# A change to a kernel

A Trainium2 kernel in Tile. Each change is traced through the code before it is run; then its result is given, and at the end why.

## The inputs

From the reference program:

~~~python
D_MODEL = 1024
BATCH = 1
SEQ = 512
DEPTH = 2
N_MIXERS = 2
N_META = 16
EXPAND = 2
E_POOL = EXPAND * D_MODEL
POOL_WINDOWS = (2, 4, 8, 16)
N_POOL_GROUPS = len(POOL_WINDOWS)
POOL_GROUP_DIM = E_POOL // N_POOL_GROUPS
E_HGRN = EXPAND * D_MODEL
HGRN_HEAD_DIM = 128
N_HGRN_HEADS = E_HGRN // HGRN_HEAD_DIM
CHUNK = 64
PAD_FRONT = (-N_META) % CHUNK
N_POOL_LAYERS = (DEPTH + 1) // 2
N_HGRN_LAYERS = DEPTH // 2
EPS = 1e-6
DEPTH_2 = 1
MLA_HEADS = 8
MLA_Q_RANK = 384
MLA_KV_RANK = 256
MLA_NOPE_DIM = 64
MLA_ROPE_DIM = 32
MLA_V_DIM = 64
MLA_QK_DIM = MLA_NOPE_DIM + MLA_ROPE_DIM
FOX_HEADS = 8
FOX_HEAD_DIM = 64
FOX_WIDTH = FOX_HEADS * FOX_HEAD_DIM
MIX_WIDTH = MLA_HEADS * MLA_V_DIM + FOX_WIDTH
ROPE_THETA = 10000.0
BLOCK_Q = 128
IN_SPLITS = (MLA_Q_RANK, MLA_KV_RANK, MLA_ROPE_DIM, FOX_WIDTH, FOX_WIDTH, FOX_WIDTH, FOX_HEADS)
IN_WIDTH = sum(IN_SPLITS)
PEER_HEADS = 8
N_KEYS = 128
N_EXPERTS = N_KEYS * N_KEYS
PEER_QDIM = 256
PEER_HALF = PEER_QDIM // 2
def setup_inputs(seed=0):
    out = dict(first_inputs(seed))
    for name, value in second_inputs(seed + 1).items():
        if name != "x":
            out[name + "_2"] = value
    return out
def setup_inputs(seed=0):
    import zlib
    import numpy as np
    out = dict(_drawn_inputs(seed))
    spreads = {}
    factors = {'b_ada_2': 5.865,
     'norm1_g_2': 8.0,
     'mla_qa_g_2': 8.0,
     'mla_kva_g_2': 8.0,
     'mla_q_g_2': 8.0,
     'mla_k_g_2': 8.0,
     'fox_q_g_2': 8.0,
     'fox_k_g_2': 8.0,
     'norm2_g_2': 6.728}
    for name, (base, spread) in spreads.items():
        noise = np.random.default_rng([zlib.crc32(name.encode()), seed]).standard_normal(out[name].shape)
        drawn = base * np.exp(spread * noise) if base else spread * noise
        out[name] = __import__('jax').numpy.asarray(drawn.astype(out[name].dtype))
    for name, factor in factors.items():
        out[name] = (out[name] * factor).astype(out[name].dtype)
    return out
~~~

## The kernel

This version passes the check below. Parts that the changes do not touch are left out, as marked.

~~~python
from contextlib import ExitStack
import numpy as np
import concourse.bass as bass
import concourse.tile as tile
from concourse import mybir
from concourse._compat import with_exitstack
F32 = mybir.dt.float32
F32R = mybir.dt.float32r
BF = mybir.dt.bfloat16
I32 = mybir.dt.int32
U32 = mybir.dt.uint32
AF = mybir.ActivationFunctionType
ALU = mybir.AluOpType
AX = mybir.AxisListType
PSUM = bass.MemoryType.PSUM
D = 1024
KD = D // 128
T = 512
NM = 16
TT = T + NM
# ... lines 21 to 26 stand in the diff
    norm_w0=8, norm_w1=8, pool_scale=16, lb0=16, lb1=16, o_norm=16, final_w=8, c=8,
    b_ada=48, g1=8, g2=8, qa_g=3, kva_g=2,
)
VOFF = {}
_o = 0
for _k, _n in VECS.items():
    VOFF[_k] = _o
    _o += _n
NVEC = _o
class K:
    pass
def pieces(n):
    return [(0, n - 256), (n - 256, n)]
def w_pools(s, ctx, raw, hl):
    if raw:
        s.wraw = ctx.enter_context(s.tc.tile_pool(name="wraw", reuse_waits="tile", bufs=raw))
    if hl:
        s.whl = ctx.enter_context(s.tc.tile_pool(name="whl", reuse_waits="tile", bufs=hl))
def fetch_w(s, src):
    raw = s.wraw.tile([128, 2048], F32, name="wraw")[:, :src.shape[-1]]
    s.nc.sync.dma_start(out=raw, in_=src)
    return raw
def split_w(s, raw, gran=1024):
    out = []
    for j in range(0, raw.shape[-1], gran):
        a = raw[:, j:j + gran]
        hi, lo = s.gran()
        s.nc.scalar.activation(hi[:, :gran], a, AF.Copy)
        split_lo(s, lo[:, :gran], a, hi[:, :gran])
        out.append((hi, lo))
    return out
def load_w(s, src, gran=1024):
    return split_w(s, fetch_w(s, src), gran)
def split_lo(s, lo, a, hi):
    s.nlo += 1
    eng = s.nc.gpsimd if s.lo_pool[s.nlo % len(s.lo_pool)] else s.nc.vector
    ins = eng.tensor_tensor(lo, a, hi.bitcast(F32), op=ALU.subtract)
    if eng is s.nc.gpsimd:
        s.last_pool = ins
def mm3(s, ps, wh, wl, xh, xl, start, stop):
    nc = s.nc
# ... lines 68 to 81 stand in the diff
        add_sq(s, acc, x[:, k, :], k, pool, tags[1 + k % (len(tags) - 1)], bufs)
    return acc
def token_chunks(n):
    out, t0 = [], 0
    if n % 128:
        out.append((0, n % 128))
        t0 = n % 128
    while t0 < n:
        out.append((t0, t0 + 128))
        t0 += 128
    return out
def bcast_rows(s, dst, r, chunks):
    nc = s.nc
    for g in range(0, len(chunks), 4):
        pb = s.ms.tile([128, 512], F32, name="ms")
        o = 0
        for c in range(g, min(g + 4, len(chunks))):
            a, b = chunks[c]
            nc.tensor.transpose(pb[:, o:o + b - a], r[:b - a, c:c + 1].to_broadcast([b - a, 128]), s.ident[:b - a, :b - a])
            o += b - a
        a0 = chunks[g][0]
        nc.scalar.activation(dst[:, a0:a0 + o], pb[:, :o], AF.Copy)
def rms_cols(s, acc, n, pool, nk=KD):
    nc = s.nc
    chunks = token_chunks(n)
    m = len(chunks)
    ps = s.ms.tile([128, 512], F32, name="ms")
    r = pool.tile([128, 8], F32, name="rms_r", bufs=1)
    nc.gpsimd.memset(r, 1.0)
    for c in reversed(range(m)):
        a, b = chunks[c]
        nc.tensor.matmul(ps[:b - a, c:c + 1], acc[:, a:b], s.ones[:, 0:1], start=True, stop=True)
    for c, (a, b) in enumerate(chunks):
        if c == 0 or c == 1 and chunks[0][1] < 128:
            w = 1 if b - a < 128 else m - c
# ... lines 117 to 125 stand in the diff
def split_k(s, hi, lo, x, col):
    s.nc.scalar.activation(hi, x, AF.Copy, scale=col)
    s.nc.vector.scalar_tensor_tensor(lo, x, col, hi.bitcast(F32), op0=ALU.mult, op1=ALU.subtract)
def mod_begin(s, p):
    nc = s.nc
    s.csil = p.tile([128, D], F32, name="csil")
    c = s.d["c_row"]
    nc.gpsimd.dma_start(out=s.csil, in_=bass.AP(tensor=c.tensor, offset=c.offset, ap=[[0, 128], [1, D]]))
    nc.scalar.activation(s.csil, s.csil, AF.Silu)
    s.mod_pool = p
def mod_part(s, j):
    nc = s.nc
    raw = s.mod_pool.tile([128, D], F32, name="mraw", bufs=2)
    nc.gpsimd.dma_start(out=raw, in_=s.d["w_ada"][j])
    return nc.vector.scalar_tensor_tensor(raw, raw, 1.0, s.csil, op0=ALU.mult, op1=ALU.mult, accum_out=s.mod[:, j:j + 1])
def mod_end(s):
    s.nc.vector.tensor_tensor(s.mod, s.mod, s.vec("b_ada"), op=ALU.add)
def rope_tables(s, p):
# ... lines 144 to 153 left out
    nc.vector.tensor_scalar(n, a, float(1.0 / (2.0 * np.pi)), magic, op0=ALU.mult, op1=ALU.add)
    nc.vector.tensor_scalar(n, n, magic, None, op0=ALU.subtract)
    c1 = 6.28125
    c2 = float(np.float32(np.round((2 * np.pi - c1) * 2.0 ** 21) / 2.0 ** 21))
    c3 = float(2 * np.pi - c1 - c2)
    for cc in (c1, c2, c3):
        nc.vector.scalar_tensor_tensor(a, n, -cc, a, op0=ALU.mult, op1=ALU.add)
    nc.vector.tensor_scalar(a, a, 3.1415925, -3.1415925, op0=ALU.min, op1=ALU.max)
    nc.scalar.activation(s.sin, a, AF.Sin)
    nc.scalar.activation(n, a, AF.Sin, scale=0.5)
    nc.vector.tensor_tensor(n, n, n, op=ALU.mult)
    nc.vector.tensor_scalar(s.cos, n, -2.0, 1.0, op0=ALU.mult, op1=ALU.add)
def hn_tiles(s, ctx):
    ph = ctx.enter_context(s.tc.tile_pool(name="hn", reuse_waits="tile", bufs=1))
    hi = ph.tile([128, KD, TT], F32R, name="hn_hi")
    lo = ph.tile([128, KD, TT], F32R, name="hn_lo")
    return hi, lo, ph.tile([128, TT], F32, name="R")
def pool_layer(s):
    nc, tc, h = s.nc, s.tc, s.h
    with ExitStack() as ctx:
        hctx = ExitStack()
# ... lines 175 to 184 stand in the diff
        sc = p.tile([128, 4, PADN + TT], F32, name="sc")
        for z in (sa, sb, sc):
            nc.gpsimd.memset(z[:, :, 0:PADN], 0.0)
        uh = p.tile([128, 4, TT], F32R, name="uh")
        ul = p.tile([128, 4, TT], F32R, name="ul")
        sg = p.tile([128, 4, TT], F32, name="sg")
        state = {}
        mi = iter(range(48))
        def mods(ins, n=1):
            with tc.issue_after(ins.ins):
                for _ in range(n):
                    j = next(mi, None) if hasattr(s, "csil") else None
                    if j is not None:
                        mod_part(s, j)
        def proj(src, evac):
            for j in range(2):
                w = pre.pop() if pre else load_w(s, src[j])
                for mm in range(2):
                    m = 2 * j + mm
                    for a, b in pieces(TT):
                        ps = s.pj.tile([128, 512], F32, name="pj")
                        for k in range(8):
                            wh, wl = w[k // 4]
                            c0 = (k % 4) * 256 + mm * 128
                            mm3(s, ps[:, :b - a], wh[:, c0:c0 + 128], wl[:, c0:c0 + 128], hi[:, k, a:b], lo[:, k, a:b], k == 0, k == 7)
                        ins = evac(m, a, b, ps[:, :b - a])
                    mods(ins)
        def v_stage(g):
            w = WINDOWS[g]
            def evac(m, a, b, ps):
                ins = nc.vector.tensor_tensor(sa[:, m, PADN + a:PADN + b], ps, R[:, a:b], op=ALU.mult)
                if b == TT:
                    ins = windows(m)
                return ins
            def windows(m):
                cur, nxt = sa, sb
                d = 1
                while d < w:
                    eng = nc.gpsimd if d >= 4 else nc.vector
                    eng.tensor_tensor(nxt[:, m, PADN:], cur[:, m, PADN:], cur[:, m, PADN - d:PADN - d + TT], op=ALU.add)
                    cur, nxt = nxt, (sc if nxt is sb else sb)
                    d *= 2
                nc.vector.tensor_tensor(cur[:, m, PADN:PADN + 16], cur[:, m, PADN:PADN + 16], s.corr[:, g * 16:(g + 1) * 16], op=ALU.mult)
                u = p.tile([128, TT], F32, name="u", bufs=2)
# ... lines 229 to 231 left out
            proj([s.d["pool_w_v"][2 * g + j] for j in range(2)], evac)
        def gate_stage(g):
            def evac(m, a, b, ps):
                x = p.tile([128, 272], F32, name="xg", bufs=2)[:, :b - a]
                ins = nc.vector.tensor_tensor(x, ps, R[:, a:b], op=ALU.mult)
# ... lines 237 to 239 left out
        def grp_stage(g):
            w = load_w(s, s.d["pool_w_grp"][g])
            yh = p.tile([128, 4, TT], F32R, name="yh", bufs=1)
            yl = p.tile([128, 4, TT], F32R, name="yl", bufs=1)
            for m in range(4):
                y = p.tile([128, TT], F32, name="y", bufs=2)
                for a, b in pieces(TT):
# ... lines 247 to 252 left out
                    nc.vector.scalar_tensor_tensor(y[:, a:b], ps[:, :b - a], s.vec("pool_scale")[:, f:f + 1], sg[:, m, a:b], op0=ALU.mult, op1=ALU.mult)
# ... lines 254 to 256 left out
        def out_stage(g):
            yh, yl = state.pop(g)
            srcs = [(j, s.d["pool_w_out"][2 * g + j]) for j in range(2)]
            if g < len(WINDOWS) - 1:
                out_proj(s, srcs, yh, yl, 0, pieces(TT))
# ... lines 262 to 264 left out
            s.hn = nhi, nlo, _ = hn_tiles(s, s.hctx)
            acc = p.tile([128, 272], F32, name="y", bufs=2)
            A, B = pieces(TT)
            def after(k, piece):
                if piece == 1:
                    x = h[:, k, A[0]:A[1]]
                    split_k(s, nhi[:, k, A[0]:A[1]], nlo[:, k, A[0]:A[1]], x, s.vec("norm_w1")[:, k:k + 1])
                    add_sq(s, acc, x, k, p, "u", 2)
            out_proj(s, srcs, yh, yl, 0, (A, B), by_piece=True, after=after)
            s.hn_r = rms_cols(s, acc, A[1] - A[0], s.const)
        G = len(WINDOWS)
        v_stage(0)
        pm = ctx.enter_context(tc.tile_pool(name="p1m", reuse_waits="tile", bufs=1, side="right"))
# ... lines 278 to 290 left out
def hgrn_layer(s):
    nc, tc, h = s.nc, s.tc, s.h
    with ExitStack() as ctx:
        hctx = s.hctx
        hi, lo, R = s.hn
        p = ctx.enter_context(tc.tile_pool(name="p2", reuse_waits="tile", bufs=1, side="right"))
        w2 = ctx.enter_context(tc.tile_pool(name="p2w", reuse_waits="tile", bufs=2, side="right"))
        A, B = pieces(TT)
        rr = {0: s.hn_r}
        xb = h[:, :, B[0]:B[1]]
        scaled_split(s, hi[:, :, B[0]:B[1]], lo[:, :, B[0]:B[1]], xb, s.vec("norm_w1"))
        acc = sum_sq(s, xb, B[1] - B[0], w2, ("k", "s1"), KD, 2)
        lb = p.tile([128, 6, 16], F32, name="lb")
        l0, l1 = s.vec("lb0"), s.vec("lb1")
# ... lines 305 to 308 left out
        nc.vector.tensor_tensor(lb[:, 3], lb[:, 1], lb[:, 2], op=ALU.add)
# ... lines 310 to 312 left out
        nc.vector.tensor_tensor(lb[:, 3], lb[:, 1], lb[:, 2], op=ALU.add)
        nc.vector.tensor_tensor(lb[:, 4], lb[:, 3], lb[:, 1], op=ALU.subtract)
        nc.vector.tensor_scalar(lb[:, 5], lb[:, 4], -1.0, 1.0, op0=ALU.mult, op1=ALU.add)
# ... lines 316 to 321 left out
        cmask = p.tile([128, TT], F32, name="cmask")
# ... lines 323 to 331 left out
        def proj(w, j, lo_t, after=None):
            res = []
            rng = [(NM, TT)] if lo_t else pieces(TT)
            for a, b in rng:
                ps = s.pj.tile([128, 512], F32, name="pj")
                for k in range(8):
                    wh, wl = w[k // 4]
                    c0 = (k % 4) * 256 + j * 128
                    mm3(s, ps[:, :b - a], wh[:, c0:c0 + 128], wl[:, c0:c0 + 128], hi[:, k, a:b], lo[:, k, a:b], k == 0, k == 7)
# ... lines 341 to 344 left out
        def evac(dst, off, pss):
            for a, b, ps in pss:
                nc.vector.tensor_tensor(dst[:, a - off:b - off], ps, R[:, a:b], op=ALU.mult)
        wq = {}
        def load(hd, c):
            wq[hd, c] = load_w(s, s.d["hgrn_w"][hd, c] if hd < HG else s.d["hgrn_w_out"][2 * (HG // 4 - 2) + c])
        def stage_a1(hd):
# ... lines 352 to 355 left out
            if hd == 0:
                def first():
                    bcast_rows(s, R[:, A[0]:A[1]], *rr[0])
                    rr[1] = rms_cols(s, acc, B[1] - B[0], p)
                after = [first, lambda: None, lambda: bcast_rows(s, R[:, B[0]:B[1]], *rr[1])]
            xf = p.tile([128, TT], F32, name="xf")
# ... lines 362 to 366 left out
            x["s1"] = w2.tile([128, TT], F32, name="s1")
            x["k"] = w2.tile([128, TT], F32, name="k")
# ... lines 369 to 371 left out
            sq = p.tile([128, T], F32, name="sq")
            nc.scalar.activation(sq, xq, AF.Sigmoid)
            nc.vector.scalar_tensor_tensor(x["q"], xq, oml[:, hd:hd + 1], sq, op0=ALU.mult, op1=ALU.mult)
            nc.vector.tensor_scalar(x["s1"], x["s1"], 2.0611536e-9, None, op0=ALU.max)
            st[hd] = x
        def stage_a2(hd):
# ... lines 378 to 380 left out
            xi = p.tile([128, TT], F32, name="xi")
# ... lines 382 to 392 left out
            sgm = p.tile([128, T], F32, name="sq")
            nc.scalar.activation(sgm, xg, AF.Sigmoid)
            nc.vector.scalar_tensor_tensor(x["sg"], xg, s.vec("o_norm")[:, hd:hd + 1], sgm, op0=ALU.mult, op1=ALU.mult)
        def blk(ap, B):
            return ap.rearrange("p (n b) -> p n b", b=B)
        def stage_b1(hd):
# ... lines 399 to 403 left out
            b = p.tile([128, TT], F32, name="b")
            nc.vector.tensor_tensor_scan(b, cmask, g, 0.0, op0=ALU.mult, op1=ALU.add)
# ... lines 406 to 440 left out
            Ke = p.tile([128, TT], F32, name="Ke")
# ... lines 442 to 464 left out
            for c in range(3):
                nc.vector.scalar_tensor_tensor(S[:, c + 1], S[:, c], eb[:, c * 128 + 127:c * 128 + 128], pS[:, (c + 1) * 128:(c + 2) * 128], op0=ALU.mult, op1=ALU.add)
# ... lines 467 to 487 left out
        def b2_start(hd):
# ... lines 489 to 499 left out
            nc.vector.tensor_scalar(ss, ss, 1.0 / 128, EPS, op0=ALU.mult, op1=ALU.add)
# ... lines 501 to 504 left out
        def b2_end(hd):
# ... lines 506 to 510 left out
            y = p.tile([128, T], F32, name="sq")
# ... lines 512 to 523 left out
        def out_tail(ks, a, b):
            yh, yl = ys[HG // 4 - 1]
            for j in range(2):
                for mm in range(4):
# ... lines 528 to 533 left out
                    nc.vector.tensor_tensor(h[:, m, NM + a:NM + b], h[:, m, NM + a:NM + b], ps, op=ALU.add)
# ... lines 535 to 556 left out
        for j in range(2):
            tails.append(load_w(s, s.d["hgrn_w_out"][2 * (HG // 4 - 1) + j]))
# ... lines 559 to 565 left out
        sq = [w2.tile([128, 2, T // 2], F32, name=n) for n in ("d", "d", "q", "q")]
        final_squares(s, *H0, [t[:, e] for t in sq for e in range(2)])
# ... lines 568 to 570 left out
def out_proj(s, srcs, yh, yl, off, rngs, pre=None, by_piece=False, after=None):
    nc = s.nc
    def piece(w, m, a, b):
# ... lines 574 to 578 left out
        nc.vector.tensor_tensor(s.h[:, m, off + a:off + b], s.h[:, m, off + a:off + b], ps[:, :b - a], op=ALU.add)
    if by_piece:
        ws = [(j, load_w(s, src)) for j, src in srcs]
# ... lines 582 to 587 left out
    for j, src in srcs:
        w = pre.pop() if pre else load_w(s, src)
# ... lines 590 to 596 left out
def attn_layer(s):
# ... lines 598 to 600 left out
    with ExitStack() as ctx:
        w_pools(s, ctx, 2, 3)
        p = ctx.enter_context(tc.tile_pool(name="p4", reuse_waits="tile", bufs=1))
        pa = s.slabs.enter_context(tc.tile_pool(name="p4a", reuse_waits="tile", bufs=1, side="right"))
        def slab(dt):
            return pa.tile([128, 2, T], dt, name="act", bufs=NSLAB)
        act = [slab(F32R) for _ in range(KD)]
        gf = pa.tile([128, 8], F32, name="gf")
        nc.vector.scalar_tensor_tensor(gf, sc1, 1.0, s.vec("g1"), op0=ALU.add, op1=ALU.mult)
        nc.vector.tensor_tensor(gf, gf, s.vec("final_w"), op=ALU.mult)
        def scales(half):
            o = half * 256
            bcast_rows(s, Rs[:, 1], s.fr[:, half, 1], [(o, o + 128), (o + 128, o + 256)])
            bcast_rows(s, Rs[:, 0], s.fr[:, half, 0], [(o, o + 128), (o + 128, o + 256)])
        def hmod(half):
            ts = slice(half * 256, half * 256 + 256)
            for k in range(KD):
# ... lines 618 to 620 left out
                nc.vector.scalar_tensor_tensor(act[k][:, 1, ts], tmp, sh1[:, k:k + 1], act[k][:, 0, ts].bitcast(F32), op0=ALU.add, op1=ALU.subtract)
# ... lines 622 to 626 left out
        gc = p.tile([128, 4], F32, name="gc")
        nc.gpsimd.dma_start(out=gc, in_=s.d["gcols"])
        b_f = rows[:, 64:72]
        sq_, sf_ = 96 ** -0.5, 0.125
        nc.vector.tensor_scalar(gc[0:64, 0:1], gc[0:64, 0:1], sq_, None, op0=ALU.mult)
        nc.vector.tensor_scalar(gc[0:64, 2:3], gc[0:64, 2:3], sf_, None, op0=ALU.mult)
# ... lines 633 to 648 left out
        def tm_proj(srcs, n, act, nk, per, tt=range(4)):
            pss = {t: s.pj.tile([128, 512], F32, name="pj") for t in tt}
            k = 0
            for src in srcs:
                for wh, wl in load_w(s, src, per * n):
                    for kk in range(per):
                        for t in tt:
# ... lines 656 to 661 left out
                            nc.tensor.matmul(o, al[:, ts], h_, start=False, stop=(k == nk - 1))
# ... lines 663 to 667 left out
        def inv_rms(ss, n, cols):
            nc.vector.tensor_scalar(ss, ss, 1.0 / n, EPS, op0=ALU.mult, op1=ALU.add)
            nc.gpsimd.tensor_tensor(ss, ss, s.mhalf[:, :cols], op=ALU.pow)
        def head_scale(raw, dh):
# ... lines 672 to 674 left out
            nc.vector.tensor_reduce(ss, nr[:, :, :dh], axis=AX.X, op=ALU.add)
# ... lines 676 to 678 left out
        def transposes(src, dh, t, dst, g):
            for half in range(2):
# ... lines 681 to 683 left out
                for e in range(2):
                    o = dst[2 * half + e][:dh, :, t * 128:(t + 1) * 128]
# ... lines 686 to 694 left out
        def fox_norm(raw, t, g, dst, last):
            nr = head_scale(raw, 64)
            if last is None:
# ... lines 698 to 700 left out
            transposes(nr, 65, t, dst, g)
        def mla_norm(raw, t, qk, dst, g):
            nr = head_scale(raw, 96)
            a, b = nr[:, :, 64:80], nr[:, :, 80:96]
            tab = [bc(rope[:, qk, j, t], [128, 8, 16], 1) for j in range(4)]
            rt = p.tile([128, 4, 8, 16], F32, name="rt")
            nc.vector.tensor_tensor(rt[:, 0], a, tab[0], op=ALU.mult)
            nc.gpsimd.tensor_tensor(rt[:, 1], b, tab[1], op=ALU.mult)
            nc.vector.tensor_tensor(rt[:, 2], b, tab[2], op=ALU.mult)
            nc.gpsimd.tensor_tensor(rt[:, 3], a, tab[3], op=ALU.mult)
            nc.vector.tensor_tensor(a, rt[:, 0], rt[:, 1], op=ALU.subtract)
            nc.vector.tensor_tensor(b, rt[:, 2], rt[:, 3], op=ALU.add)
            transposes(nr, 96, t, dst, g)
        def c_norm(craw, off, w, nt, gvec, dst):
            ss = p.tile([128, 4], F32, name="css", bufs=2)
            for t in range(4):
                sq = p.tile([128, 8, 96], F32, name="nrm", bufs=2)
                nc.scalar.activation(sq.rearrange("p a b -> p (a b)")[:, :w], craw[t][:, off:off + w], AF.Square, accum_out=ss[:, t:t + 1])
# ... lines 719 to 721 left out
            for f in range(nt):
# ... lines 723 to 725 left out
                nc.scalar.activation(dst[:, f, 0], pt, AF.Copy, scale=gvec[:, f:f + 1])
                nc.vector.scalar_tensor_tensor(dst[:, f, 1], pt, gvec[:, f:f + 1], dst[:, f, 0].bitcast(F32), op0=ALU.mult, op1=ALU.subtract)
        def forget_gates():
# ... lines 729 to 732 left out
            nc.scalar.activation(za, za, AF.Ln, bias=s.ones[:, 0:1])
# ... lines 734 to 736 left out
            for c in range(4):
                for b in range(c + 1):
                    nc.tensor.matmul(pf[:, c * 8:(c + 1) * 8], s.cc("tri") if b == c else s.ones, lf[:, b], start=(b == 0), stop=(b == c))
# ... lines 740 to 782 left out
        def stream(units, extra, lead=1):
            q = []
            for n in range(len(units) + lead):
# ... lines 786 to 788 left out
                if n >= lead:
                    attend(*q[n - lead])
                    q[n - lead] = None
                    if n - lead in extra:
                        extra[n - lead]()
        craw = [new_raw() for _ in range(4)]
# ... lines 795 to 797 left out
        for half in range(2):
            tt = (2 * half, 2 * half + 1)
            pss = tm_proj([s.d["w_in_c"][j] for j in range(2)], 296, act_h, 8, 2, tt)
            for t in tt:
                nc.scalar.activation(craw[t][:, :256], pss[t][:, :256], AF.Copy)
                nc.vector.tensor_copy(kpe[:, t], pss[t][:, 256:288])
                nc.vector.tensor_tensor(fl[:, t], pss[t][:, 288:296], b_f, op=ALU.add)
# ... lines 805 to 812 left out
        for k in range(KD):
            nc.vector.scalar_tensor_tensor(x[:, k], x[:, k], s.vec("final_w")[:, k:k + 1], Rs[:, 0], op0=ALU.mult, op1=ALU.mult)
        c_norm(craw, 0, 256, 2, s.vec("kva_g"), ckT)
# ... lines 816 to 818 left out
        c_norm(craw, 256, 384, 3, s.vec("qa_g"), cqT)
        raws = [fox_raw(pss[t]) for t in range(4)]
        pss = tm_proj([s.d["w_in_f"][1, j] for j in range(2)], 512, act_h, 8, 2)
        fq = [slab(F32) for _ in range(4)]
        for t in range(4):
            fox_norm(raws[t], t, gc[:, 2:3], fq, None)
        raws = [fox_raw(pss[t]) for t in range(4)]
        pss = tm_proj([s.d["w_in_f"][2, j] for j in range(2)], 512, act_h, 8, 2)
        fk = [slab(F32) for _ in range(4)]
        for t in range(4):
            fox_norm(raws[t], t, gc[:, 3:4], fk, fneg[:, t])
        for t in range(4):
            nc.scalar.activation(Vb[:, t].rearrange("p a b -> p (a b)"), pss[t], AF.Copy)
        def mla_q_proj():
            raw = [new_raw().rearrange("p (a b) -> p a b", a=8) for _ in range(4)]
            for half in range(2):
                pss = tm_proj([s.d["w_uq"][half]], 384, lambda k: (cqT[:, k, 0], cqT[:, k, 1]), 3, 1)
                for t in range(4):
                    nc.scalar.activation(raw[t][:, 4 * half:4 * half + 4].rearrange("p a b -> p (a b)"), pss[t][:, :384], AF.Copy)
            return raw
        def mla_k_proj():
            raw = [new_raw().rearrange("p (a b) -> p a b", a=8) for _ in range(4)]
            for half in range(2):
                pss = tm_proj([s.d["w_ukv"][half]], 512, lambda k: (ckT[:, k, 0], ckT[:, k, 1]), 2, 1)
                for t in range(4):
                    pv = pss[t].rearrange("p (h e) -> p h e", h=4)
                    nc.scalar.activation(raw[t][:, 4 * half:4 * half + 4, :64], pv[:, :, :64], AF.Copy)
                    nc.vector.tensor_copy(Va[:, t, 4 * half:4 * half + 4], pv[:, :, 64:])
            for t in range(4):
                nc.gpsimd.tensor_copy(raw[t][:, :, 64:96], bc(kpe[:, t], [128, 8, 32], 1))
            return raw
        extra = {}
        raw_q = mla_q_proj()
        mq = [slab(F32) for _ in range(4)]
# ... lines 853 to 859 stand in the diff
        extra[9] = k_start
        for t in range(4):
            extra[14 + 4 * t] = lambda t=t: mla_norm(st["raw"][t], t, 1, mk, gc[:, 1:2])
        stream([(fq, fk, Vb, 65, h, i, 4) for h in range(8) for i in range(4)], extra)
        stream([(mq, mk, Va, 96, h, i, 0) for h in range(8) for i in range(4)], {})
        s.oT = oT
def final_squares(s, a, b, sq):
    s.sq = sq
    for k in range(KD):
        s.nc.scalar.activation(sq[k], s.h[:, k, NM + a:NM + b], AF.Square)
def final_stats(s, half):
    nc = s.nc
    ps = s.ms.tile([128, 512], F32, name="ms")
    for k in range(KD):
        for c in range(2):
            nc.tensor.matmul(ps[:, 2 * c:2 * c + 2], s.sq[k][:, c * 128:(c + 1) * 128], s.of[:, k], start=(k + c == 0), stop=(k == KD - 1 and c == 1), skip_group_check=True)
    pv = ps[:, 0:4].rearrange("p (c two) -> p two c", two=2)
    r, t = s.fr[:, half], s.fr[:, half, 2]
    nc.vector.tensor_scalar(r[:, 0], pv[:, 0], 1.0 / D, EPS, op0=ALU.mult, op1=ALU.add)
    nc.vector.reciprocal(t, r[:, 0])
    nc.vector.tensor_tensor(t, t, pv[:, 1], op=ALU.mult)
    nc.vector.tensor_scalar(r[:, 1], t, 1.0 / D, EPS, op0=ALU.mult, op1=ALU.add)
    nc.gpsimd.tensor_tensor(r[:, 0:2], r[:, 0:2], s.mhalf[:, :4].rearrange("p (a b) -> p a b", a=2), op=ALU.pow)
# ... lines 883 to 888 stand in the diff
E1, E2 = 1, 2
QU = (1, 3, 5, 7, 9, 11, 13, 15)
GT = 16
CAND = ((0, 2, 16), (2, 2, 5), (4, 4, 3), (8, 8, 1))
def top16(s, p, src, vals, idx, n):
    nc = s.nc
    nc.vector.max(vals[:, 0:8], src)
    nc.vector.max_index(idx[:, 0:8], vals[:, 0:8], src)
    rest = p.tile([128, n], F32, name=f"rest{n}", bufs=2)
    nc.vector.match_replace(rest, vals[:, 0:8], src, -3e38)
    nc.vector.max(vals[:, 8:16], rest)
    nc.vector.max_index(idx[:, 8:16], vals[:, 8:16], rest)
def peer(s, out, stop):
    nc, tc = s.nc, s.tc
    x = s.h[:, :, NM:]
    ga1, sh2, sc2, ga2 = (s.mod[:, 8 * j:8 * j + 8] for j in range(2, 6))
    CG = 3
    with ExitStack() as ctx:
        dram = ctx.enter_context(tc.tile_pool(name="dr", bufs=1, space=bass.MemoryType.DRAM))
        Gd = dram.tile([TD // GT, 128, 128, GT], F32, name="Gd")
        Ad = dram.tile([NA, 128, TD], F32, name="Ad")
# ... lines 910 to 913 left out
        s.lo_pool = (0, 1)
        pA = ctx.enter_context(tc.tile_pool(name="psA", reuse_waits="tile", bufs=2, space=PSUM))
        act = [p0.tile([128, T], F32R, name=f"h2_{k}") for k in range(16)]
        hi, lo = act[0::2], act[1::2]
# ... lines 918 to 920 left out
        nc.vector.scalar_tensor_tensor(gs, sc2, 1.0, s.vec("g2"), op0=ALU.add, op1=ALU.mult)
        Rs = [pt.tile([128, 256], F32, name=f"R{half}") for half in range(2)]
        def w_o(half, js):
            ts = slice(half * 256, half * 256 + 256)
            for j in js:
                w = load_w(s, s.d["w_o"][j])
                for mm in range(2):
# ... lines 928 to 933 left out
                    nc.vector.scalar_tensor_tensor(x[:, m, ts], ps, ga1[:, m:m + 1], x[:, m, ts], op0=ALU.mult, op1=ALU.add)
        def squares(half):
            return sum_sq(s, x[:, :, half * 256:half * 256 + 256], 256, pt, ("ssq", "sqb"), KD, 2)
        tail = {}
        def h2(half, ks):
            ts = slice(half * 256, half * 256 + 256)
            for k in ks:
                tmp = pt.tile([128, 256], F32, name="tmp", bufs=2)
                nc.vector.scalar_tensor_tensor(tmp, x[:, k, ts], gs[:, k:k + 1], Rs[half], op0=ALU.mult, op1=ALU.mult)
                nc.vector.tensor_scalar(tmp, tmp, sh2[:, k:k + 1], None, op0=ALU.add)
                nc.scalar.activation(hi[k][:, ts], tmp, AF.Copy)
                nc.vector.tensor_tensor(lo[k][:, ts], tmp, hi[k][:, ts].bitcast(F32), op=ALU.subtract)
# ... lines 946 to 951 left out
        def qp_mm(w, m, ps, a, b):
            for k in range(8):
                wh, wl = w[k // 4]
                c0 = (k % 4) * 256 + (m % 2) * 128
                mm3(s, ps[:, a:b], wh[:, c0:c0 + 128], wl[:, c0:c0 + 128], hi[k][:, a:b], lo[k][:, a:b], k == 0, k == 7)
        w_o(0, range(4))
        acc = squares(0)
        w_o(1, (0,))
        r = rms_cols(s, acc, 256, pt)
        w_o(1, (1,))
        bcast_rows(s, Rs[0], *r)
# ... lines 963 to 977 left out
        w = load_w(s, s.d["w_pq"][0])
        acc = squares(1)
        early = {}
        for m in range(EARLY):
            if m % 2 == 0 and m:
                w = load_w(s, s.d["w_pq"][m // 2])
# ... lines 984 to 986 left out
            if m == E1:
                r = rms_cols(s, acc, 256, pt)
            if m == E2:
                bcast_rows(s, Rs[1], *r)
        h2(1, range(8))
        def gather_steps():
            for hd in range(8):
                for k in range(16):
                    c = 16 * hd + k
                    row = p.tile([128, D], F32, name="grow", bufs=5)
                    with tc.issue_after(s.last_pool.ins):
                        nc.gpsimd.indirect_dma_start(out=row, out_offset=None, in_=s.d["peer_u"], in_offset=bass.IndirectOffsetOnAxis(ap=gidx[:, c:c + 1], axis=0))
                    nc.vector.scalar_tensor_tensor(row, row, 1.0, h2t, op0=ALU.mult, op1=ALU.mult, accum_out=ga[:, c:c + 1])
                    yield
                w = ga[:, 16 * hd:16 * hd + 16]
                nc.scalar.activation(w, w, AF.Gelu_apprx_tanh)
                nc.vector.tensor_tensor(w, w, gg[:, 16 * hd:16 * hd + 16], op=ALU.mult)
                for k in range(16):
                    c = 16 * hd + k
                    row = p.tile([128, D], F32, name="grow", bufs=5)
                    with tc.issue_after(s.last_pool.ins):
                        nc.gpsimd.indirect_dma_start(out=row, out_offset=None, in_=s.d["peer_v"], in_offset=bass.IndirectOffsetOnAxis(ap=gidx[:, c:c + 1], axis=0))
                    nc.vector.scalar_tensor_tensor(yg, row, ga[:, c:c + 1], yg, op0=ALU.mult, op1=ALU.add)
                    yield
        gsteps = gather_steps()
        def gather(n):
# ... lines 1013 to 1018 stand in the diff
                ublk[j], ublk[j + 1] = w
            wh, wl = ublk.pop(j)
            ps = pA.tile([128, 512], F32, name="A")[:, :TD]
            for k in range(KD):
                c = slice(k * 128, (k + 1) * 128)
                mm3(s, ps, wh[:, c], wl[:, c], hi[k][:, :TD], lo[k][:, :TD], k == 0, k == KD - 1)
            a = p.tile([128, TD], F32, name="gA", bufs=3)
            nc.scalar.activation(a, ps, AF.Gelu_apprx_tanh)
            return a
        with actx:
            q = actx.enter_context(tc.tile_pool(name="p5a", reuse_waits="tile", bufs=1))
            qctx = ExitStack()
            q1 = qctx.enter_context(tc.tile_pool(name="p5q", reuse_waits="tile", bufs=1))
            skT = q1.tile([128, 16, 128], F32, name="skT")
            nc.scalar.dma_start(out=skT, in_=s.d["skT"])
            tv = q.tile([128, 4, 16, 16], F32, name="tv")
            ti = q.tile([128, 4, 16, 16], U32, name="ti")
            tops = q.tile([128, 4, 8, 16], F32, name="tops")
            topc = q.tile([128, 4, 8, 16], U32, name="topc")
            order = (3, 0, 1, 2)
            nu = 0
            for m in range(16):
# ... lines 1041 to 1043 left out
                else:
                    if m % 2 == 0:
                        w = load_w(s, s.d["w_pq"][m // 2])
# ... lines 1047 to 1055 left out
                for c in order:
                    top16(s, q, sc[:, c], tv[:, c, m], ti[:, c, m], 128)
                if m % 2:
# ... lines 1059 to 1061 left out
                    for a0, na, nb in CAND:
                        v1 = tv[:, :, m - 1, a0:a0 + na].rearrange("p c (a o) -> p c a o", o=1).to_broadcast([128, 4, na, nb])
                        v2 = tv[:, :, m, 0:nb].rearrange("p c (o b) -> p c o b", o=1).to_broadcast([128, 4, na, nb])
                        nc.vector.tensor_tensor(cand[:, :, o:o + na * nb].rearrange("p c (a b) -> p c a b", a=na), v1, v2, op=ALU.add)
                        o += na * nb
                    for c in order:
                        top16(s, q, cand[:, c], tops[:, c, hd], topc[:, c, hd], 62)
                if m in QU:
                    nc.scalar.dma_start(out=Ad[nu], in_=u_mm(nu))
                    nu += 1
# ... lines 1072 to 1074 left out
            def post(c):
# ... lines 1076 to 1081 left out
                nc.vector.tensor_reduce(sm, g, axis=AX.X, op=ALU.add)
# ... lines 1083 to 1090 left out
                nc.vector.tensor_scalar(ja, pos, 16.0, -53.0, op0=ALU.is_ge, op1=ALU.add)
                for st in (32.0, 37.0, 42.0, 45.0, 48.0, 51.0):
                    nc.vector.scalar_tensor_tensor(ja, pos, st, ja, op0=ALU.is_ge, op1=ALU.add)
                nc.vector.scalar_tensor_tensor(ja, pos, 53.0, ja, op0=ALU.max, op1=ALU.add)
                nc.vector.tensor_scalar(jb, pos, 30.0, None, op0=ALU.add)
                for lo_, hi_, wd in ((0.0, 2.0, 16.0), (2.0, 4.0, 5.0), (4.0, 8.0, 3.0), (8.0, 15.0, 1.0)):
                    nc.vector.tensor_scalar(cl, ja, hi_, lo_, op0=ALU.min, op1=ALU.max)
                    nc.vector.scalar_tensor_tensor(jb, cl, -wd, jb, op0=ALU.mult, op1=ALU.add)
                for two in range(2):
# ... lines 1100 to 1103 left out
                    of = oh.rearrange("p h k j -> p (h k) j")
                    nc.vector.tensor_tensor(of, bc(iota16, [128, 128, 16], 1), bc(jf, [128, 128, 16], 2), op=ALU.is_equal)
                    nc.gpsimd.tensor_tensor(oh, oh, xf.rearrange("p h (o j) -> p h o j", o=1).to_broadcast([128, 8, 16, 16]), op=ALU.mult)
                    e = q.tile([128, 128], F32, name=f"e{two}", bufs=2)
                    nc.vector.tensor_reduce(e, of, axis=AX.X, op=ALU.add)
# ... lines 1109 to 1111 left out
            nc.vector.scalar_tensor_tensor(gidx, e1, 128.0, e2, op0=ALU.mult, op1=ALU.add)
            nc.vector.tensor_copy(gg, g)
            def g_steps():
                iota = s.cc("iota")
                for c in range(TD // 128):
# ... lines 1117 to 1119 left out
                        nc.tensor.transpose(pt[:, j * 128:(j + 1) * 128], e[j], s.ident)
                    eT = q2.tile([128, 3, 128], F32, name="eT", bufs=2)
                    nc.scalar.activation(eT.rearrange("p a b -> p (a b)"), pt[:, :384], AF.Copy)
                    yield
                    for t0 in range(0, 128, GT):
                        gb = q2.tile([128, 128, GT], F32, name="gb", bufs=2)
                        for t1 in range(0, GT, 4):
                            pg = ms.tile([128, 512], F32, name="ms")
                            t = t0 + t1
                            L = q2.tile([128, 4, 128], F32, name="L", bufs=3)
                            nc.vector.tensor_tensor(L, bc(iota, [128, 4, 128], 1), bc(eT[:, 0, t:t + 4], [128, 4, 128], 2), op=ALU.is_equal)
                            for t2 in range(4):
                                Rr = q2.tile([128, 128], F32, name="Rr", bufs=6)
                                nc.vector.tensor_scalar(Rr, iota, eT[:, 1, t + t2:t + t2 + 1], eT[:, 2, t + t2:t + t2 + 1], op0=ALU.is_equal, op1=ALU.mult)
                                nc.tensor.matmul(pg[:, t2 * 128:(t2 + 1) * 128], L[:, t2], Rr, start=True, stop=True)
                            nc.scalar.activation(gb[:, :, t1:t1 + 4].rearrange("p e t -> p t e"), pg.rearrange("p (t e) -> p t e", t=4), AF.Copy)
                            yield
                        tb = (c * 128 + t0) // GT
# ... lines 1138 to 1156 stand in the diff
        for i in range(64):
            if iv >= n_v or iu < n_uv and iu * n_v <= iv * n_uv:
                order += [NA + 2 * iu, NA + 2 * iu + 1]
                iu += 1
            else:
                order += [2 * iv, 2 * iv + 1]
                iv += 1
        gview = Gd.rearrange("b p e t -> p b e t")
        gcache = {}
        def g_block(j):
            grp = j // 8
            if grp not in gcache:
                t = r.tile([128, TD // GT, 8, GT], F32, name="gr", bufs=3)
                nc.scalar.dma_start(out=t, in_=gview[:, :, grp * 8:(grp + 1) * 8, :])
                gcache[grp] = t
            return gcache[grp][:, :, j % 8, :]
        def v_mm(n, j, a):
            first, last = n == 0, n == len(order) - 1
            w = r.tile([128, TD], F32, name="W", bufs=2)
            nc.vector.tensor_tensor(w.rearrange("p (b t) -> p b t", t=GT), a.rearrange("p (b t) -> p b t", t=GT), g_block(j), op=ALU.mult)
            wh = r.tile([128, TD], F32R, name="Wh", bufs=2)
            wl = r.tile([128, TD], F32R, name="Wl", bufs=2)
            nc.scalar.activation(wh, w, AF.Copy)
            s.last_pool = nc.gpsimd.tensor_tensor(wl, w, wh.bitcast(F32), op=ALU.subtract)
            if j % 2 == 0:
                v = load_w(s, s.d["peer_vt"][:, j // 2])
                vblk[j], vblk[j + 1] = v
            vh, vl = vblk.pop(j)
            for c in range(TD // 128):
                cs = slice(c * 128, (c + 1) * 128)
                for n2 in range(2):
                    ns = slice(n2 * 512, (n2 + 1) * 512)
# ... lines 1189 to 1195 stand in the diff
                a = u_mm(j)
            else:
                a = p.tile([128, TD], F32, name="gA", bufs=3)
                nc.scalar.dma_start(out=a, in_=Ad[j])
            v_mm(n, j, a)
            want = left * (n + 1) // (len(order) - 4)
            gather(max(0, want - done))
            done = max(done, want)
        gather(256)
        rctx.close()
        r = ctx.enter_context(tc.tile_pool(name="p5c", reuse_waits="tile", bufs=1))
        yt = r.tile([128, 4, D], F32, name="yt")
        for c in range(3):
            nc.scalar.activation(yt[:, c, 0:512], ys[c][0], AF.Copy)
            nc.vector.tensor_copy(yt[:, c, 512:], ys[c][1])
        for k in range(KD):
            pt = pA.tile([128, 512], F32, name="A")
            for c in range(4):
                src = yg if c == CG else yt[:, c]
                nc.tensor.transpose(pt[:, c * 128:(c + 1) * 128], src[:, k * 128:(k + 1) * 128], s.ident)
            o = r.tile([128, T], F32, name="o", bufs=2)
            nc.vector.scalar_tensor_tensor(o, pt, ga2[:, k:k + 1], x[:, k], op0=ALU.mult, op1=ALU.add)
            nc.sync.dma_start(out=out[k], in_=o)
@with_exitstack
def body(ctx, tc, d, out, stop=None, dbg=None):
    nc = tc.nc
    s = K()
    s.nc, s.tc, s.d = nc, tc, d
    s.nlo = 0
    s.gran = lambda: tuple(s.whl.tile([128, 1024], F32R, name=n) for n in ("whi", "wlo"))
    s.lo_pool = (0, 0, 0, 1)
    const = ctx.enter_context(tc.tile_pool(name="const", reuse_waits="tile", bufs=1))
    s.const = const
    pctx = ExitStack()
    s.ms = pctx.enter_context(tc.tile_pool(name="ms", reuse_waits="tile", bufs=4, space=PSUM))
    s.pj = pctx.enter_context(tc.tile_pool(name="pj", reuse_waits="tile", bufs=4, space=PSUM))
    s.h = const.tile([128, KD, TT], F32, name="h")
# ... lines 1233 to 1242 stand in the diff
    s.ones = cb[:, COFF["ones"]:COFF["ones"] + 128]
    s.mhalf = cb[:, COFF["mhalf"]:COFF["mhalf"] + 32]
    s.cc = lambda n: cb[:, COFF[n]:COFF[n] + CONSTS[n].shape[1]]
# ... lines 1246 to 1254 stand in the diff
        if dbg is not None and name in dbg:
            nc.sync.dma_start(out=dbg[name], in_=t)
    s.dump = dump
    wctx = ExitStack()
    w_pools(s, wctx, 2, 4)
    pool_layer(s)
    dump("h1", s.h)
    if stop == 1:
        s.hctx.close()
        wctx.close()
        pctx.close()
        return
    hgrn_layer(s)
    wctx.close()
    dump("h2", s.h)
    if stop == 2:
        pctx.close()
# ... lines 1272 to 1276 left out
def _consts():
    c = {}
    c["ident"] = np.eye(128)
    c["ones"] = np.ones((128, 128))
    c["mhalf"] = np.full((128, 32), -0.5)
    corr = np.ones((4, 16))
# ... lines 1283 to 1306 left out
def layout(i):
# ... lines 1308 to 1310 left out
    h0 = np.concatenate([f["meta_tokens"], f["x"][0]], axis=0).T
    d["h0"] = h0.reshape(KD, 128, TT)
    d["consts"] = np.concatenate(list(CONSTS.values()), axis=1)
    v = dict(
        norm_w0=f["norm_w"][0], norm_w1=f["norm_w"][1], pool_scale=f["pool_scale"][0],
        lb0=f["hgrn_lb_logits"][0], lb1=f["hgrn_lb_logits"][1], o_norm=f["hgrn_o_norm"][0],
        final_w=f["final_norm_w"], c=f["c_2"][0], b_ada=f["b_ada_2"], g1=f["norm1_g_2"], g2=f["norm2_g_2"],
# ... lines 1318 to 1321 left out
    d["pool_w_v"], d["pool_w_gate"] = w[:8], w[8:]
# ... lines 1323 to 1330 left out
    one = np.ones(64, np.float32)
# ... lines 1332 to 1348 left out
def kernel(**inputs):
# ... lines 1350 to 1359 left out
    out = nc.dram_tensor("out_0_dram", (KD, 128, T), F32, kind="ExternalOutput").ap()
# ... lines 1361 to 1365 left out
~~~

## The check

Each version is built for the chip and then run in the instruction-level simulator with its race detector on. The run must end, and the outputs must be finite and agree with the reference within bounds. A version can fail by a data race, a semaphore race, a deadlock, NaN or inf, wrong values, a read of memory that it has not written, or a refusal by the build. The simulator fills memory that was never written with NaN and refuses most reads of bytes that still belong to an earlier tile. Tile gives a tile its slot at its first write; tiles of one tag take their slots in the order in which the code first writes them, while other ready work may be reordered; a deadlock over slots is found when the kernel is built.

## Change 1, to the kernel above

~~~diff
--- before.py
+++ after.py
@@ -21,6 +21,8 @@
 EPS = 1e-6
 WINDOWS = (2, 4, 8, 16)
 HG = 16
+KS = 2
+SQP = 1
 MG = 2
 NSLAB = 18
 VECS = dict(
@@ -68,14 +70,14 @@
     nc.tensor.matmul(ps, wh, xh, start=start, stop=False)
     nc.tensor.matmul(ps, wh, xl, start=False, stop=False)
     nc.tensor.matmul(ps, wl, xh, start=False, stop=stop)
-def add_sq(s, acc, x, k, pool, tag, bufs):
+def add_sq(s, acc, x, k, pool, tag, bufs, eng=None):
     nc = s.nc
     if k == 0:
         nc.scalar.activation(acc, x, AF.Square)
         return
     sq = pool.tile([128, x.shape[-1]], F32, name=tag, bufs=bufs)
     nc.scalar.activation(sq, x, AF.Square)
-    nc.vector.tensor_tensor(acc, acc, sq, op=ALU.add)
+    (eng or nc.vector).tensor_tensor(acc, acc, sq, op=ALU.add)
 def sum_sq(s, x, n, pool, tags, nk, bufs):
     acc = pool.tile([128, n], F32, name=tags[0])
     for k in range(nk):
@@ -117,9 +119,6 @@
             nc.vector.tensor_scalar(r[:b - a, c:c + w], ps[:b - a, c:c + w], 1.0 / (nk * 128), EPS, op0=ALU.mult, op1=ALU.add)
     nc.gpsimd.tensor_tensor(r[:, :m], r[:, :m], s.mhalf[:, :m], op=ALU.pow)
     return r, chunks
-def rms_rows(s, x, n, dst, pool, nk=KD, tags=("ssq", "ssq_a", "ssq_b"), bufs=1):
-    acc = sum_sq(s, x, n, pool, tags, nk, bufs)
-    bcast_rows(s, dst, *rms_cols(s, acc, n, pool, nk))
 def scaled_split(s, hi, lo, x, vec, nk=KD):
     for k in range(nk):
         split_k(s, hi[:, k, :], lo[:, k, :], x[:, k, :], vec[:, k:k + 1])
@@ -175,10 +174,23 @@
         hi, lo, R = hn_tiles(s, hctx)
         p = ctx.enter_context(tc.tile_pool(name="p1", reuse_waits="tile", bufs=1, side="right"))
         nw = s.vec("norm_w0")
-        scaled_split(s, hi, lo, h, nw)
-        pre = [load_w(s, s.d["pool_w_v"][0])]
+        h0 = s.d["h0"].rearrange("k p t -> p k t")
+        nc.sync.dma_start(out=h[:, 0:2], in_=h0[:, 0:2])
+        pre = [fetch_w(s, s.d["pool_w_v"][0])]
+        for k in range(2, KD, 2):
+            nc.sync.dma_start(out=h[:, k:k + 2], in_=h0[:, k:k + 2])
+        nc.gpsimd.dma_start(out=s.cb, in_=s.d["consts"])
+        nc.gpsimd.memset(s.of[:, :, 0], 1.0)
+        fw = s.vec("final_w")
+        nc.gpsimd.tensor_tensor(s.of[:, :, 1], fw, fw, op=ALU.mult)
+        scaled_split(s, hi[:, 0:KS], lo[:, 0:KS], h[:, 0:KS], nw, KS)
+        pre = [split_w(s, pre[0])]
+        scaled_split(s, hi[:, KS:], lo[:, KS:], h[:, KS:], nw[:, KS:], KD - KS)
         with tc.tile_pool(name="p1s", reuse_waits="tile", bufs=1, side="right") as ps_:
-            rms_rows(s, h, TT, R, ps_)
+            acc = ps_.tile([128, TT], F32, name="ssq")
+            for k in range(KD):
+                add_sq(s, acc, h[:, k], k, ps_, "ssq_a", 2, nc.gpsimd if SQP else nc.vector)
+            bcast_rows(s, R, *rms_cols(s, acc, TT, ps_))
         PADN = 16
         sa = p.tile([128, 4, PADN + TT], F32, name="sa")
         sb = p.tile([128, 4, PADN + TT], F32, name="sb")
@@ -853,7 +865,7 @@
         mk = []
         st = {}
         for t in range(4):
-            extra[1 + 3 * t] = lambda t=t: mla_norm(raw_q[t], t, 0, mq, gc[:, 0:1])
+            extra[2 + 3 * t] = lambda t=t: mla_norm(raw_q[t], t, 0, mq, gc[:, 0:1])
         def k_start():
             st["raw"] = mla_k_proj()
             mk.extend(slab(F32) for _ in range(4))
@@ -883,6 +895,8 @@
     nc.vector.tensor_tensor(r[:, 1], r[:, 0], r[:, 1], op=ALU.mult)
 TD = 384
 NA = 80
+G0, GR = 40, 6
+PRE = 6
 SIDE = 2
 EARLY = 4
 H2 = 4
@@ -1013,6 +1027,12 @@
             for _ in range(n):
                 next(gsteps, None)
         ublk, vblk = {}, {}
+        early_g = [0]
+        def ahead(j, gather):
+            nc.scalar.dma_start(out=Ad[j], in_=u_mm(j))
+            n = max(0, j + 1 - G0) * GR // 4
+            gather(n - early_g[0])
+            early_g[0] = max(n, early_g[0])
         def u_mm(j):
             if j % 2 == 0:
                 w = load_w(s, s.d["peer_ut"][j // 2])
@@ -1138,19 +1158,18 @@
                         nc.scalar.dma_start(out=Gd[tb], in_=gb)
             s.lo_pool = (1,)
             side = g_steps()
-            for j in range(nu, NA):
-                a = u_mm(j)
-                nc.scalar.dma_start(out=Ad[j], in_=a)
-                for _ in range(SIDE):
-                    next(side, None)
-                gather(1 if j >= 24 else 0)
+            while True:
+                ahead(nu, gather)
+                if not sum(next(side, 0) is None for _ in range(SIDE)):
+                    break
+                nu += 1
+            nu += 1
             for _ in side:
                 pass
         yp = ctx.enter_context(tc.tile_pool(name="psY", reuse_waits="tile", bufs=1, space=PSUM))
         rctx = ExitStack()
         r = rctx.enter_context(tc.tile_pool(name="p5b", reuse_waits="tile", bufs=1))
         ys = [[yp.tile([128, 512], F32, name=f"y{c}{n}") for n in range(2)] for c in range(TD // 128)]
-        s.lo_pool = (0, 0, 0, 1)
         order = []
         n_uv, n_v = (128 - NA) // 2, NA // 2
         iu = iv = 0
@@ -1189,7 +1208,13 @@
                     nc.tensor.matmul(ys[c][n2], wh[:, cs], vh[:, ns], start=first, stop=False)
                     nc.tensor.matmul(ys[c][n2], wh[:, cs], vl[:, ns], start=False, stop=False)
                     nc.tensor.matmul(ys[c][n2], wl[:, cs], vh[:, ns], start=False, stop=last)
-        left = 256 - (NA - 24)
+        for j in range(nu, NA):
+            ahead(j, gather)
+            if j == NA - PRE:
+                g_block(order[0])
+                g_block(next(j for j in order if j < NA))
+        s.lo_pool = (0, 0, 0, 1)
+        left = 256 - early_g[0]
         done = 0
         for n, j in enumerate(order):
             if j >= NA:
@@ -1233,10 +1258,7 @@
     vecs = const.tile([128, NVEC], F32, name="vecs")
     nc.sync.dma_start(out=vecs, in_=d["vecs"])
     s.vec = lambda n: vecs[:, VOFF[n]:VOFF[n] + VECS[n]]
-    for k in range(KD):
-        nc.scalar.dma_start(out=s.h[:, k, :], in_=d["h0"][k])
     cb = const.tile([128, NCONST], F32, name="cb")
-    nc.gpsimd.dma_start(out=cb, in_=d["consts"])
     s.cb = cb
     s.ident = cb[:, COFF["ident"]:COFF["ident"] + 128]
     s.corr = cb[:, COFF["corr"]:COFF["corr"] + 64]
@@ -1246,9 +1268,6 @@
     s.mod = const.tile([128, 48], F32, name="mod")
     s.fr = const.tile([128, 2, 3, 2], F32, name="fr")
     s.of = const.tile([128, KD, 2], F32, name="of")
-    nc.gpsimd.tensor_copy(s.of[:, :, 0], s.ones[:, 0:KD])
-    fw = s.vec("final_w")
-    nc.gpsimd.tensor_tensor(s.of[:, :, 1], fw, fw, op=ALU.mult)
     s.sin = const.tile([128, 4, 16], F32, name="sin")
     s.cos = const.tile([128, 4, 16], F32, name="cos")
     def dump(name, t):
~~~

### Trace

1. The hunks in diff order:
 - Constants `KS = 2` and `SQP = 1`.
 - `add_sq` gains `eng`, so the accumulate may run on GpSimd.
 - `rms_rows` is deleted.
 - `pool_layer`: `h` arrives by four two-row sync DMAs around `fetch_w`. The `cb` DMA and the `s.of` writes move here, the weight split sits between two `scaled_split` calls, and the squares loop is inlined (tags `ssq`, `ssq_a`).
 - `extra[1 + 3 * t]` becomes `extra[2 + 3 * t]`.
 - Constants `G0, GR = 40, 6` and `PRE = 6`.
 - New `ahead` and `early_g` (DRAM `Ad`, tag `gA`, gather count).
 - The `while True` loop over `side` replaces `range(nu, NA)`, and the early `lo_pool` reset goes.
 - A second `ahead` loop under pool `p5b`, with two early `g_block` calls (tag `gr`) and a new `left`.
 - `body` drops the `h`, `cb` and `s.of` writes.

2. `h`: who writes it before its first read? `h0 = s.d["h0"].rearrange("k p t -> p k t")` turns (8, 128, 528) into (128, 8, 528). The DMAs cover rows 0:2, then k = 2, 4, 6, so all of 0..7 once. On the SBUF side, dim 0 of `h[:, k:k + 2]` is the partition and the later dims stay inside it, which is what the Trainium skill's SBUF page requires. The last dim is contiguous on both sides. The first reader is `scaled_split(s, hi[:, 0:KS], ..., h[:, 0:KS], nw, KS)`, written after all four DMAs. Between the removed lines and `pool_layer(s)`, `body` contains tile declarations, slices of `cb`, the `dump` definition and `w_pools`, and nothing there reads `h`.

3. `cb`: the slices `s.ident`, `s.corr`, `s.ones`, `s.mhalf` and the lambda `s.cc` are now formed before the tile's first write. Is any of them read before it? The former body reader, `nc.gpsimd.tensor_copy(s.of[:, :, 0], s.ones[:, 0:KD])`, is deleted. The replacement `memset(s.of[:, :, 0], 1.0)` needs no `cb` and gives the same value, since `c["ones"] = np.ones(...)`. The first readers are in `rms_cols` (`s.ones[:, 0:1]`, `s.mhalf`) and `bcast_rows` (`s.ident`), after `nc.gpsimd.dma_start(out=s.cb, in_=s.d["consts"])`. Slicing creates no access, and the slot comes at the first write. `s.of[:, :, 1]` reads `vecs`, whose DMA remains in `body`. Both `s.of` operations use SBUF operands, legal on GpSimd.

4. Splits: `scaled_split` loops k over `nk`. The first call handles k = 0, 1. The second uses `hi[:, KS:]`, `h[:, KS:]` and `nw[:, KS:]` with `nk = KD - KS` = 6, so its local k = 0 is global 2 and its k = 5 is global 7. Every `hn_hi`/`hn_lo` row is written once with its own column.

5. Does `pre` still hold what `proj` pops? First `pre = [fetch_w(...)]` is one raw tile; then `pre = [split_w(s, pre[0])]` is a one-element list of two (hi, lo) pairs, and `w[k // 4]` indexes them. One of two `wraw` slots and two of four slots each of `whi` and `wlo` are used, as a `load_w` would. The split waits only for its DMA, so no slot cycle appears.

6. Squares: k = 0 writes `acc` by ScalarE; k = 1..7 write `ssq_a` and run a GpSimd `tensor_tensor` add. All operands are SBUF fp32, so the GpSimd ban on PSUM is not touched. The GpSimd adds are read-modify-write of `acc` partition for partition, with dependencies tracked by Tile. Space: `ssq` plus two `ssq_a` slots, 3 * 2112 = 6336 bytes, equals the three former tags. `rms_cols` reads `acc` after k = 7. Removing `rms_rows`: its only printed use was the removed call; `hgrn_layer` and `peer` use `sum_sq` with `rms_cols`, and `sum_sq` calls `add_sq` with six positional arguments, so `eng` is None there and VectorE runs.

7. `extra`: the keys move from 1, 4, 7, 10 to 2, 5, 8, 11. Is a key overwritten? `k_start` has 9 and the mk norms have 14, 18, 22, 26, so none collides. Could raws or slabs be taken in a new order around `k_start`? Before, t = 0, 1, 2 ran ahead of 9 and t = 3 behind it at 10. Now 2, 5, 8 run ahead and 11 behind, so the order relative to `mla_k_proj` is unchanged. `mq` is complete at unit 11 of 32, before the second stream reads it. The first write of `mq` slabs moves from after unit 0 to after unit 1... whether `oT` shares the `act` tag lies in lines left out, so that order is not settled here; no printed line makes a cycle of it.

8. The side loop. `g_steps` yields once per c after `eT`, then 8 * 4 = 32 times: 33 for each of TD // 128 = 3 chunks, 99 in the printed lines. `nu` enters as 8 from `QU`. Each trip runs `ahead(nu, gather)` and two `next(side, 0)`. A live yield gives None and counts; exhaustion gives 0. Trips 1 to 49 use 98 yields (nu = 8..56). Trip 50 (nu = 57) gets one yield and one 0, sum 1, so it continues. Trip 51 (nu = 58) sums 0 and breaks. The line `nu += 1` after it makes 59. Is a block skipped or repeated? `ahead(58)` ran just before the break and the second loop starts at 59, running to 79. With the eight `QU` blocks, all 80 rows of `Ad` are written exactly once.

9. `ublk` at the handover: j = 58 is even, so `u_mm(58)` loads the pair and leaves `ublk[59]` live across the exit of `actx`. `u_mm(59)` pops it in the next `ahead`, and no other `load_w` comes between. The weight pool must outlive `actx`, and the printed `v_mm` and main-loop `u_mm` call `load_w` after that exit. j = 79 pops the last pair before `v_mm` begins, as the parity demands.

10. Gather counts: at j = 39, n = 0; at j = 40, 1 * 6 // 4 = 1; at j = 58, 19 * 6 // 4 = 28; at j = 79, 40 * 6 // 4 = 60. `gather(n - early_g[0])` advances the difference, so 60 steps are done and `left` = 196. The main loop asks at n = 127 for 196 * 128 // 124 = 202, and `gather(256)` drains whatever remains; surplus `next(gsteps, None)` is harmless. Steps run in the generator's order, so `ga` columns get the Gelu before the second half reads them. `gidx` and `gg` are written before the side loop.

11. Names in the second loop: `order`, `gview`, `gcache` and `r` are set before it, and the `j` in `next(j for j in order if j < NA)` belongs to the generator expression. For i = 0, `0 <= 0` puts 80, 81 first, so `order[0]` is 80, group 10; the first j below 80 is 0, group 0. These prefetches at j = 74 take two of three `gr` slots in the very order `v_mm` would. Later calls find them in `gcache`, so no third slot is lost.

12. Does `g_block` at j = 74 read `Gd` whole? The side loop has finished the generator, so every `nc.scalar.dma_start(out=Gd[tb], in_=gb)` precedes it in code and Tile's tracking on the DRAM tile makes the load wait. The same holds for `Ad[j]`: written by a `QU` block or by `ahead`, reloaded in the main loop. PSUM: `pA` has 2 banks and `psY` 6, total 8, the same pairing the main loop uses for `u_mm`. `ys` is not touched by the second loop. `lo_pool = (1,)` stays on through that loop, so every `wl` split is GpSimd on SBUF data, and `s.last_pool` is set before each gather.

13. Weighing: no fault was met. The riskiest new access is the early `g_block` load from `Gd` into `gr` slots, closed by the generator being finished before it and by the unchanged first-write order 10, 0. Next is `cb` sliced ahead of its DMA, closed by the absence of any reader before `rms_cols`. The left-out `oT` allocation is the remaining uncertainty. The forecast is a pass.

Verdict before the run: it passes the check (chance of passing: 88 in 100).

### Result

The version passed the check.

## Why change 1 passed

A near version read memory that it had not written, or went out of bounds:

~~~text
RuntimeError: Attempt to read data for sbuf tensor cb_67 (id: 8) accessed memory that's uninitialized
~~~

From that version to this one:

~~~diff
--- before.py
+++ after.py
@@ -181,4 +181,7 @@
             nc.sync.dma_start(out=h[:, k:k + 2], in_=h0[:, k:k + 2])
         nc.gpsimd.dma_start(out=s.cb, in_=s.d["consts"])
+        nc.gpsimd.memset(s.of[:, :, 0], 1.0)
+        fw = s.vec("final_w")
+        nc.gpsimd.tensor_tensor(s.of[:, :, 1], fw, fw, op=ALU.mult)
         scaled_split(s, hi[:, 0:KS], lo[:, 0:KS], h[:, 0:KS], nw, KS)
         pre = [split_w(s, pre[0])]
@@ -1266,7 +1269,4 @@
     s.fr = const.tile([128, 2, 3, 2], F32, name="fr")
     s.of = const.tile([128, KD, 2], F32, name="of")
-    nc.gpsimd.tensor_copy(s.of[:, :, 0], s.ones[:, 0:KD])
-    fw = s.vec("final_w")
-    nc.gpsimd.tensor_tensor(s.of[:, :, 1], fw, fw, op=ALU.mult)
     s.sin = const.tile([128, 4, 16], F32, name="sin")
     s.cos = const.tile([128, 4, 16], F32, name="cos")
~~~

The place most easily broken is the constant tile `cb`. Change 1 takes `nc.gpsimd.dma_start(out=cb, in_=d["consts"])` out of `body` and issues it in `pool_layer`, so any instruction in `body` above `pool_layer(s)` that reads a slice of `cb` would come before its only printed write. Forming `s.ones`, `s.ident` or `s.mhalf` early is harmless; reading them is not.

The near version kept `nc.gpsimd.tensor_copy(s.of[:, :, 0], s.ones[:, 0:KD])` in `body`. `s.ones` is a slice of `cb`, so that copy read bytes nobody had written, and the message names `cb_67` as uninitialized. Tile orders a read after writes that stand before it in the code; it cannot make it wait for a later one. That rule follows from the code and the message.

The passing version deletes the copy and writes `nc.gpsimd.memset(s.of[:, :, 0], 1.0)` in `pool_layer`, which needs no `cb` and gives the value of `c["ones"]`. The product `fw * fw` reads `vecs`, loaded in `body`, and moved along without being at fault. The first printed reads of `cb`, `s.ones[:, 0:1]` and `s.mhalf` in `rms_cols`, follow the DMA. In the kernel before the change the same copy was safe because the DMA stood above it.

On a chip. No chip run of this version is shown, and a pass in the simulator leaves that open.

The trace in hindsight. The forecast was right. Step 3 decided it: it asked who reads `cb` before its DMA, named the deleted `tensor_copy` as the former reader, and closed on the `memset` and on `rms_cols`, which is what the near version's message confirms. The recounts hold: 99 yields, `nu` 58 at the break and 59 after it, 28 and 60 early gathers, `left` 196, 202 asked at n = 127, 6336 bytes for the squares tags. At least two details are false, and neither of the two touches the verdict. Step 6 says that `sum_sq` calls `add_sq` with six positional arguments; it passes seven, and `eng` is still None. Step 7 says that the first write of the `mq` slabs moves from after unit 0 to after unit 1; `extra[n - lead]()` runs after `attend(*q[n - lead])`, so keys 1 and 2 put it after unit 1 and after unit 2, counted from 0. Step 7 left the `oT` slab order open on left-out lines; the pass shows that no slot deadlock arose there. Step 9 inferred the lifetime of the weight pool from later printed `load_w` calls; its creation is not printed.

To carry over. When a load of a constant tile is moved later, list every instruction that reads any alias of that tile between the old and new place, and check that each now stands after the load or no longer reads it.
